# A change to a kernel

A Trainium2 kernel in raw Bass. Each change is traced through the code before it is run; then its result is given, and at the end why.

## The inputs

From the reference program:

~~~python
D_MODEL = 1024
BATCH = 1
SEQ = 512
DEPTH = 1
GRID_W = 64
CTX_LEN = 256
D_MIX = D_MODEL
GLA_WIDTH = D_MIX // 2
GLA_HEADS = 4
GLA_DV = GLA_WIDTH // GLA_HEADS
GLA_DK = GLA_DV // 2
GLA_QK = GLA_HEADS * GLA_DK
GLA_LOWRANK = 16
GLA_TAU = 16.0
GLA_CHUNK = 64
SC_WIDTH = D_MIX - GLA_WIDTH
D_FF = 2816
EPS = 1e-6
COL_K = 0
COL_V = COL_K + GLA_QK
COL_AF = COL_V + GLA_WIDTH
COL_AB = COL_AF + GLA_LOWRANK
COL_Q = COL_AB + GLA_LOWRANK
COL_OG = COL_Q + GLA_QK
COL_SB = COL_OG + GLA_WIDTH
COL_SC = COL_SB + SC_WIDTH
COL_SX = COL_SC + SC_WIDTH
D_IN = COL_SX + SC_WIDTH
POOL_WINDOWS = (2, 4, 8, 16)
N_POOL_GROUPS = len(POOL_WINDOWS)
POOL_WIDTH = D_MODEL
POOL_GROUP = POOL_WIDTH // N_POOL_GROUPS
HEAD_DIM = 64
N_Q_HEADS = D_MODEL // HEAD_DIM
N_KV_HEADS = 2
GQA_GROUP = N_Q_HEADS // N_KV_HEADS
WINDOW = 128
BLOCK = 128
ROPE_DIM = HEAD_DIM // 4
ROPE_THETA = 500000.0
Q_WIDTH = N_Q_HEADS * HEAD_DIM
KV_WIDTH = N_KV_HEADS * HEAD_DIM
CONV_WIDTH = 3
def setup_inputs(seed=0):
    out = dict(first_inputs(seed))
    for name, value in second_inputs(seed + 1).items():
        if name != "x":
            out[name + "_2"] = value
    return out
def setup_inputs(seed=0):
    import zlib
    import numpy as np
    out = dict(_drawn_inputs(seed))
    spreads = {}
    factors = {'b_af': 3.888,
     'b_ab': 5.084,
     'g_head': 3.786,
     'b_sc': 8.0,
     'b_cf': 8.0,
     'attn_norm_2': 2.886,
     'b_gate_2': 3.86,
     'q_norm_2': 8.0,
     'k_norm_2': 8.0,
     'sinks_2': 52.571,
     'conv_b_2': 5.133,
     'ffn_norm_2': 3.351}
    for name, (base, spread) in spreads.items():
        noise = np.random.default_rng([zlib.crc32(name.encode()), seed]).standard_normal(out[name].shape)
        drawn = base * np.exp(spread * noise) if base else spread * noise
        out[name] = jnp.asarray(drawn.astype(out[name].dtype))
    for name, factor in factors.items():
        out[name] = (out[name] * factor).astype(out[name].dtype)
    return out
~~~

## The kernel

This version passes the check below. Parts that the changes do not touch are left out, as marked.

~~~python
import concourse.bass as bass
from concourse import mybir
from contextlib import ExitStack
import numpy as np
F32 = mybir.dt.float32
F32R = mybir.dt.float32r
I32 = mybir.dt.int32
ALU = mybir.AluOpType
ACT = mybir.ActivationFunctionType
AX = mybir.AxisListType
P = 128
D = 1024
T = 512
TC = 256
KT = D // P
EPS = 1e-6
GH, DK, DV = 4, 64, 128
TAU = 16.0
CHUNKS = T // P
ALL_CHUNKS = (T + TC) // P
FF = 2816
FT = FF // P
GRID = 64
ROWS = T // GRID
QH, HD = 16, 64
KV = 2
# ... lines 27 to 81 left out
    same = lambda n: (i[:, None] // n) == (i[None, :] // n)
# ... lines 83 to 91 left out
class Order:
    def __init__(self, engine, semaphore):
        self.engine, self.semaphore, self.count, self.loop = engine, semaphore, 0, None
# ... lines 95 to 97 left out
    def wait(self):
        self.engine.wait_ge(self.semaphore, self.count if self.loop is None else self.loop[0] * self.loop[1] + self.count)
# ... lines 100 to 103 left out
        self.count, self.loop = self.base + self.loop[1] * self.turns, None
def build_program(nc, a, out):
# ... lines 106 to 123 left out
    small = sb("small", [P, 96])
# ... lines 125 to 134 left out
    dec = sb("dec", [P, GH, ALL_CHUNKS])
# ... lines 136 to 138 left out
    head_root, head_rinv = sb("head_root", [P, CHUNKS, GH]), sb("head_rinv", [P, CHUNKS, GH])
# ... lines 140 to 148 left out
    N = region(14, [("norm_sq", [P, 2, T], F32), ("norm_acc", [P, T], F32), ("norm_root", [P, T], F32),
                    ("norm_rinv", [P, T], F32), ("norm_t", [P, 2, T], F32)],
               [("g_e", [P, 2, T], F32), ("g_z", [P, 2, T], F32), ("g_att", [P, T], F32), ("g_qe", [P, T], F32),
# ... lines 152 to 154 left out
    M = {}
    with ExitStack() as mix1:
# ... lines 157 to 159 left out
        M |= region(44, [("ada_first", [P, 5, KT, 2 * P], F32), ("cond_wide", [P, KT, 32], F32)],
                    [("p1", [P, GH, T], F32), ("p2", [P, GH, T], F32), ("G", [P, ALL_CHUNKS, 512], F32),
                     ("SS", [P, CHUNKS, 512], F32), ("ada", [P, 2, 2, 512], F32)],
                    [("yg_hi", [P, 4, T], F32R), ("yg_lo", [P, 4, T], F32R), ("og", [P, GH, T], F32)])
        M |= region(2, [("ada_acc_0", [P, 512], F32)])
        M |= region(24, [("x_tok", [P, ALL_CHUNKS, D], F32)],
                    [("v_tok", [P, ALL_CHUNKS, 512], F32), ("B", [P, GH, T + TC], F32)],
                    [("mo", [P, KT, T], F32)])
        M |= region(8, [("ctxT", [P, KT, TC], F32)], [("k_ctx", [P, GH, TC], F32), ("s_tmp", [P, 512], F32)], [("oT", [P, GH, T], F32)])
# ... lines 169 to 184 left out
                    [("scores_sb", [P, 8, 2 * P], F32)])
        scope.pop()
    sb("region_mixers_and_ffn", [P, 96 * 256])
    norm_sq, norm_acc, norm_root, norm_rinv, norm_t, g_e, g_z, g_att, g_qe, ada_acc_1, kd, v2, pt_sb, share = N.values()
    hc_hi, hc_lo, ys_hi, ys_lo, p1, p2, yg_hi, yg_lo = (M[k] for k in (
        "hc_hi", "hc_lo", "ys_hi", "ys_lo", "p1", "p2", "yg_hi", "yg_lo"))
    x_tok, v_tok, B, mo, G, og, SS, ctxT, k_ctx, s_tmp, oT, ada = (M[k] for k in (
        "x_tok", "v_tok", "B", "mo", "G", "og", "SS", "ctxT", "k_ctx", "s_tmp", "oT", "ada"))
    ada_first, cond_wide = M["ada_first"], M["cond_wide"]
    par_rows, cond_rows, al, gw, c_sc, c_p, c_acc = (M[k] for k in ("par_rows", "cond_rows", "al", "gw", "c_sc", "c_p", "c_acc"))
    f_hi, f_lo, f_acc, f_act = (M[k] for k in ("f_hi", "f_lo", "f_acc", "f_act"))
    ada_acc = (M["ada_acc_0"], ada_acc_1) * 3 + (norm_root, norm_rinv)
    pl_hi, pl_lo, y2_hi, y2_lo, ya, qkv, rinv_2, ga, squares2, qT, kT, pw, rot, scores_sb = (M[k] for k in (
        "pl_hi", "pl_lo", "y2_hi", "y2_lo", "ya", "qkv", "rinv_2", "ga", "squares2", "qT", "kT", "pw", "rot", "scores_sb"))
    ps = ctx.enter_context(nc.psum_tensor("ps", [P, 8, 512], F32))
    def const(name, n=1, rows=P):
        return cst[0:rows, CONST[name]:CONST[name] + n]
# ... lines 202 to 204 left out
    def taken(step):
        return 2 * step + 2 + (step + 1) // LV
    TURN_BANKS = [0, 1, 6, 7, 0, 1, 6, 7, 0, 1, 6, 1, 6, 1]
    PAIR_ORDER = [4, 5, 6, 7, 0, 1, 2, 3]
    PAIR_BANKS = {4: 2, 5: 2, 6: 4, 7: 4, 0: 5, 1: 2, 2: 4, 3: 1}
# ... lines 210 to 215 stand in the diff
                  ("conv_w_2_a", 0, 88, row("conv_w_2")[0:88, :]), ("conv_w_2_b", 0, 44, row("conv_w_2")[88:132, :])]
    PAR_DMAS = len(PAR_LOADS)
    sems = {}
    def S(name):
        if name not in sems:
            sems[name] = ctx.enter_context(nc.semaphore(name))
        return sems[name]
    def columns(w, first):
        return lambda i: (w[0:D, bass.ds(first + P * i, P)].rearrange("(k p) m -> p k m", p=P), KT)
    def rows(w, first, n):
# ... lines 226 to 237 left out
    PHASES = [
        ("low", 1, 1, columns(w_in, COL_AF)), ("k", 2, 1, columns(w_in, COL_K)), ("q", 2, 1, columns(w_in, COL_Q)),
        ("v", 4, 1, rows(w_in, COL_V, 2)),
        ("branch", 16, 4, [columns(w_in, c) for c in (COL_OG, COL_SB, COL_SC, COL_SX)]),
        ("out_s", 4, 1, quarters(a["w_out"], 4 * P)), ("out_g", 4, 1, quarters(a["w_out"], 0)),
        ("up", 44, 2, [columns(a["w_up"], 0), columns(a["w_up"], FF)]),
        ("down", DOWN_UNITS, 1, down_pieces(a["w_down"])),
        ("q2a", 4, 1, rows(w_in2, COL2_Q, 2)), ("q2b", 4, 1, rows(w_in2, COL2_Q + 512, 2)),
        ("kv2", 2, 1, rows(w_in2, COL2_KV, 4)),
        ("pool", 4, 1, columns(w_in2, 0)), ("gp_first", 2, 1, columns(w_in2, COL2_GP)),
        ("pool_late", 4, 1, columns(w_in2, 4 * P)), ("gp_early", EARLY - 2, 1, columns(w_in2, COL2_GP + 2 * P)),
        ("wpool", 2, 1, rows(a["w_pool_2"], 0, 4)), ("gp", 8 - EARLY, 1, columns(w_in2, COL2_GP + EARLY * P)),
# ... lines 250 to 254 left out
    FIRST, at = {}, 0
    for name, n, _, _ in PHASES:
        FIRST[name] = at
        at += n
    UNITS = at
# ... lines 260 to 263 left out
    PIECE_SLOTS, DOWN_SLOTS, DOWN_FIRST = 5, 2, 24
    ada_loaded = [S(f"ada_loaded_{s}") for s in range(PIECE_SLOTS)]
    def ada_place(n):
        if n < DOWN_FIRST:
            s = n % PIECE_SLOTS
            return (ada[:, s, :, :] if s < 2 else v_tok[:, 2 * (s - 2):2 * (s - 2) + 2, :]), ada_loaded[s], n // PIECE_SLOTS + 1
        n -= DOWN_FIRST
        s = n % DOWN_SLOTS
        return (f_acc, f_act)[s][:, :, :], ada_first_loaded[3 + s], 1 + n // DOWN_SLOTS + 1
    def load_ada(engine, n):
        chunk, k = n // 4, 2 * (n % 4)
        place, loaded, _ = ada_place(n)
        engine.dma_start(place, a["w_ada"][k * P:(k + 2) * P, 2048 + 512 * chunk:2560 + 512 * chunk]
                         .rearrange("(k p) m -> p k m", p=P)).then_inc(loaded, 16)
    def pieces_after(u):
        first = {3: 0, 4: 5, 5: 9, 6: 9, 7: 13, 8: 21, 9: DOWN_FIRST}
        return range(first[u], first[u + 1]) if u in first and u + 1 in first else ()
    def load_par_rows(engine, half):
        engine.wait_ge(S("rows_cleared"), 1)
        for name, first, n, src in PAR_LOADS[half::2]:
            r = PAR[name] + first
            engine.dma_start(par_rows[r % P:r % P + n, r // P, :], src).then_inc(S("par_loaded"), 16)
# ... lines 286 to 300 left out
    MIX_BANKS = [0, 1, 2, 3, 7, 4, 5, 6]
    KEPT = MIX_BANKS.index(7)
    HEAD_PARTS = [slice(0, QH // 2), slice(QH // 2, QH), slice(QH, NQK)]
# ... lines 304 to 327 left out
    def _(sp):
        def load_unit(u, slot, source):
            src, n = source
# ... lines 331 to 333 left out
            sp.dma_start(raw[:, slot, 0:used].rearrange("p (k m) -> p k m", k=n), src).then_inc(raw_loaded[slot], 16)
# ... lines 335 to 340 left out
        for i, n in enumerate(PAIR_ORDER):
# ... lines 342 to 347 left out
            elif i == 5:
                sp.dma_start(x_tok[:, CHUNKS:, :], a["ctx"].rearrange("(t p) d -> p t d", p=P)).then_inc(S("ctx_loaded"), 16)
            elif i == 6:
                load_unit(1, 1, columns(w_in, COL_K)(0))
        for name, n, period, source in PHASES:
# ... lines 353 to 357 left out
            if u0 + n <= FIRST["out_s"]:
                for i in range(n):
# ... lines 360 to 363 left out
                    for n_piece in pieces_after(u0 + i):
                        if n_piece >= PIECE_SLOTS:
                            sp.wait_ge(S("ada_added"), 2 * (n_piece - PIECE_SLOTS) + 2)
# ... lines 367 to 386 left out
        for n, (k0, k1, t0, t1) in enumerate(OUT_GROUPS):
            sp.wait_ge(S("result_copied"), n + 1)
            cols = slice(k0 * P, k1 * P)
# ... lines 390 to 393 left out
    def _(pool):
# ... lines 395 to 414 left out
        def residual_odd():
            for m in range(1, KT, 2):
                pool.wait_ge(S("branch_normed"), m + 1)
                pool.tensor_tensor(xT[:, m, :], xT[:, m, :], norm_t[:, 1, :], ALU.add).then_inc(S("x_ready_pool"), 1)
# ... lines 419 to 430 left out
    def _(pe):
# ... lines 432 to 437 left out
        def channels(dst, slot, hi, lo, tiles=range(KT), first=0, last=KT - 1):
# ... lines 439 to 446 left out
        def two_units(u, i, banks, before=lambda at: None):
# ... lines 448 to 469 left out
        def ada_sum(chunk):
            pe.wait_ge(S("ada_added"), 8 * chunk + 8)
# ... lines 472 to 503 left out
        def turn_inputs(ns):
            for n in ns:
# ... lines 506 to 515 left out
                for r in range(4):
                    if n < 8:
                        src = x_tok[:, r, n * P:(n + 1) * P]
                    elif n < 10:
                        if r == 3:
                            continue
                        src = par_rows[:, 3 * (n - 8) + r, :]
                    else:
                        k = 2 * (n - 10) + r // 2
                        src = x_tok[:, CHUNKS + r % 2, k * P:(k + 1) * P]
# ... lines 526 to 613 left out
        pe.wait_ge(S("gate_min"), ALL_CHUNKS)
        for i in range(4):
            u = FIRST["v"] + i
            wait_unit(u)
            for kk in range(2):
                k = 2 * i + kk
                for t in range(ALL_CHUNKS):
                    if i == kk == 0 and t in (0, 4):
                        pe.wait_ge(S("proj_copied"), 4 if t == 0 else 12)
                    hi, lo, tt = (h_hi, h_lo, t) if t < CHUNKS else (hc_hi, hc_lo, t - CHUNKS)
# ... lines 624 to 630 left out
        def branch(tile, part):
            n, half = part // 2, part % 2
            u = FIRST["branch"] + 4 * tile + n
            if half == 0:
# ... lines 635 to 637 left out
                elif n == 0:
                    pe.wait_ge(S("sums_copied"), ALL_CHUNKS)
# ... lines 640 to 654 left out
        def states(n, c):
# ... lines 656 to 658 left out
            keys = (g_qe, g_att)[n % 2]
# ... lines 660 to 665 left out
        pe.wait_ge(S("v_copied"), ALL_CHUNKS)
        turn_keys(0)
        for n, c in enumerate(STATE_ORDER):
            if n + 1 < ALL_CHUNKS:
# ... lines 670 to 672 left out
        def level(c, n):
# ... lines 674 to 679 left out
            else:
                pe.wait_ge(S("state_read"), ALL_CHUNKS)
            for h in range(GH):
                for bank, at, half_at in ((4, 0, 1), (5, DK, 0)):
                    zh = z[at:at + DK, h, :]
# ... lines 685 to 687 left out
        def diagonal(c):
            if c >= 1:
                pe.wait_ge(S("head_scaled"), c)
            for h in range(GH):
                mm = nc.tensor.matmul(ps[:, 6, h * P:(h + 1) * P], p2[0:DK, h, c * P:(c + 1) * P],
                                      p1[0:DK, h, c * P:(c + 1) * P], start=True, stop=True)
            mm.then_inc(S("diag_mm"), 1)
        def outputs(c):
            pe.wait_ge(S("att_taken"), taken(LV * c + LV - 1))
            pe.wait_ge(S("qe_ready"), 2 * (c + 1))
            pe.wait_ge(S("states_done"), CHUNKS)
# ... lines 699 to 705 stand in the diff
            for h in range(GH):
                mm = nc.tensor.matmul(ps[:, 6, h:h + 1], c_sc[:, h * P:(h + 1) * P], const("head_mean"), start=True, stop=True)
            mm.then_inc(S("o_ss"), 1)
        def head_spread(c):
            pe.wait_ge(S("o_inverted"), c + 1)
# ... lines 711 to 714 left out
        def out_tile(name, m, hi, lo, ready):
# ... lines 716 to 719 left out
            for k in range(4):
                if m == 0:
                    pe.wait_ge(S("y_ready"), ready + k + 1)
                at = k * 256 + (m % 2) * P
                mm = triple(ps[:, MIX_BANKS[m], :], w_hi[:, u % 2, at:at + P], w_lo[:, u % 2, at:at + P],
# ... lines 725 to 729 left out
        for c in range(CHUNKS):
            for n in range(LV):
                level(c, n)
                if c < CHUNKS - 1:
                    branch(c + 1, n)
                elif n >= 2:
                    if n == 2:
                        pe.wait_ge(S("branch_act"), 2 * CHUNKS)
                        pe.wait_ge(S("branch_dve"), 3 * CHUNKS)
# ... lines 739 to 745 left out
            if c < CHUNKS - 1:
# ... lines 747 to 749 left out
        head_sums(CHUNKS - 1)
        out_tile("out_s", 6, ys_hi, ys_lo, 0)
        head_spread(CHUNKS - 1)
        pe.wait_ge(S("head_scaled"), CHUNKS)
# ... lines 754 to 760 left out
        def ffn(i, up, down, modulation, between):
            base, f = FT * i, FIRST[up]
# ... lines 763 to 782 left out
            g = FIRST[down]
# ... lines 784 to 804 left out
        def token_units(name, n_k, width, bank, first_wait, after=lambda i: None):
# ... lines 806 to 838 left out
        def turn_heads(n):
# ... lines 840 to 843 left out
            for r in range(4):
                src = qkv[:, n // 2, (4 * (n % 2) + r) * P:(4 * (n % 2) + r + 1) * P] if n < 8 else \
# ... lines 846 to 870 left out
        for i in range(2):
            u = FIRST["wpool"] + i
            wait_unit(u)
            for n in range(4):
# ... lines 875 to 878 left out
                for kk in range(2):
                    at = ((g % 2) * 2 + kk) * 256 + m * P
# ... lines 881 to 885 left out
        def scores(s):
# ... lines 887 to 892 left out
            for i in range(4):
                h = 4 * g + i
                rows = slice((h % 2) * HD, (h % 2) * HD + HD)
                dst = ps[:, 2 + i % 2, (i // 2) * 256 + (0 if n else P):(i // 2) * 256 + 256]
# ... lines 897 to 899 left out
        def turn_probs(s):
# ... lines 901 to 906 left out
            for i in range(4):
                if i == 2 and s >= 2 and s % 2 == 0:
                    pe.wait_ge(S("share_copied"), s // 2)
                for half in halves(n):
                    at = (i % 2) * 256 + half * P
# ... lines 912 to 915 left out
        def weigh(s):
# ... lines 917 to 920 left out
            at = (2 * g % 4) * P
# ... lines 922 to 990 left out
    def _(act):
        order = Order(act, S("scalar_order"))
        def activate(*args, **kw):
            return nc.scalar.activation(*args, **kw)
        act.dma_start(cst[:, 0:P], a["consts"][:, 0:P]).then_inc(S("consts_loaded"), 16)
        act.dma_start(cst[:, P:], a["consts"][:, P:]).then_inc(S("consts_loaded"), 16)
        def square(k, m, src, wait, n=T):
            wait(m)
            acc, buffers = squares_of(k)
            dst = buffers[:, m % 2, 0:n]
# ... lines 1001 to 1007 left out
            elif m == 0:
                if k >= 2:
                    act.wait_ge(S("norm_ss"), k)
                dst = acc[:, 0:n]
            elif m >= 3:
                act.wait_ge(S("norm_added"), added(k, m - 2))
            activate(dst, src(m), ACT.Square).then_inc(S("norm_squared"), 1)
        def load_sqrt(i):
            activate(small[:, 82 + i:83 + i], const("one"), ACT.Sqrt).then_inc(S("sqrt_loaded"), 1)
# ... lines 1017 to 1022 left out
        def shifted(i, m, dst, shift, n=T):
            act.wait_ge(S("norm_scaled"), KT * i + m + 1)
            activate(dst[:, m, :], normed(m)[:, 0:n], ACT.Identity, bias=shift(m)).then_inc(S("h_hi_ready"), 1)
# ... lines 1026 to 1068 left out
        def copy_k(j):
            act.wait_ge(S("units_done"), FIRST["k"] + j + 1)
            bank = 2 - 2 * j
            for i in range(2):
                activate(p2[0:DK, 2 * j + i, :], ps[i * DK:(i + 1) * DK, bank, :], ACT.Copy).then_inc(S("proj_copied"), 1)
                activate(k_ctx[0:DK, 2 * j + i, :], ps[i * DK:(i + 1) * DK, bank + 1, 0:TC], ACT.Copy).then_inc(S("proj_copied"), 1)
# ... lines 1075 to 1088 left out
        act.wait_ge(S("gate_abs"), ALL_CHUNKS)
        for f, kw in ((ACT.Exp, {"scale": -1.0}), (ACT.Ln, {"bias": const("one")})):
            for i in range(2):
                ins = activate(G[:, 3 * i:3 * i + 3, :], G[:, 3 * i:3 * i + 3, :], f, **kw)
                if f == ACT.Exp:
                    order.done(ins)
                else:
                    ins.then_inc(S("gate_log"), 1)
# ... lines 1097 to 1102 left out
        for j in range(2):
            act.wait_ge(S("units_done"), FIRST["q"] + j + 1)
            for i in range(2):
                activate(p1[0:DK, 2 * j + i, :], ps[i * DK:(i + 1) * DK, 6 + j, :], ACT.Copy, scale=DK ** -0.5)\
                    .then_inc(S("proj_copied"), 1)
        act.wait_ge(S("gate_done"), 2)
        def key_decay(n):
            act.wait_ge(S("ke_offset"), n + 1)
            e = g_e[:, n % 2, :]
            activate(e, e, ACT.Exp, scale=-1.0 / TAU).then_inc(S("ke_decay"), 1)
        for n in range(ALL_CHUNKS):
# ... lines 1114 to 1116 left out
                key_decay(1)
        act.wait_ge(S("units_done"), FIRST["v"] + 4)
        act.wait_ge(S("ada_added"), 2 * DOWN_FIRST)
        for c in range(ALL_CHUNKS):
            activate(v_tok[:, c, :], ps[:, 2 + c, :], ACT.Copy).then_inc(S("v_copied"), 1)
        for n in range(ALL_CHUNKS):
# ... lines 1123 to 1130 stand in the diff
            activate((g_qe, g_att)[n % 2][:, :], ps[:, 4 + 3 * (n % 2), :], ACT.Copy).then_inc(S("ket_copied"), 1)
        def exp_level(step):
            if step >= LV * CHUNKS:
                return
            act.wait_ge(S("offset_ready"), step + 1)
            e = g_e[:, step % 2, :].rearrange("p (g s t) -> p g s t", s=2, t=LEVELS[step % LV])
# ... lines 1137 to 1139 left out
            activate(decay[:, :, 1, :], e[:, :, 1, :], ACT.Exp, scale=const("sign")).then_inc(S("e_ready"), 1)
            activate(decay[:, :, 0, :], e[:, :, 0, :], ACT.Exp, scale=const("nsign")).then_inc(S("e_ready"), 1)
        def query_decay(c):
            if c == 0:
                act.wait_ge(S("state_mm"), ALL_CHUNKS)
            else:
                act.wait_ge(S("outputs_mm"), c)
            activate(g_qe[:, :].rearrange("p (h t) -> p h t", h=GH), B[:, :, c * P:(c + 1) * P], ACT.Exp,
                     scale=1.0 / TAU).then_inc(S("qe_decay"), 1)
        def branch_in(i):
            u = FIRST["branch"] + 4 * i
            act.wait_ge(S("units_done"), u + 1)
            activate(og[:, i, :], ps[:, 0, :], ACT.Tanh, scale=0.5).then_inc(S("branch_act"), 1)
# ... lines 1153 to 1158 left out
        def branch_center(i):
# ... lines 1160 to 1162 left out
            activate(c_acc[:, :], c_p[:, :], ACT.Identity, scale=column("w_sc", 4 + i), bias=column("b_sc", i))\
# ... lines 1164 to 1171 left out
        def head_square(c):
            act.wait_ge(S("o_copied"), c + 1)
            act.wait_ge(S("branch_dve"), 3 * min(c + 1, CHUNKS - 1) + 1)
            if c == CHUNKS - 1:
# ... lines 1176 to 1182 left out
        for c in range(CHUNKS):
# ... lines 1184 to 1198 left out
        copy_output(CHUNKS - 1)
        head_square(CHUNKS - 1)
        head_roots(CHUNKS - 1)
# ... lines 1202 to 1210 left out
        def copy_rinv(k, dst):
            act.wait_ge(S("rinv_spread"), {2: 1, 5: 2, 6: 3}[k])
            activate(dst, ps[:, stat_bank(k), :], ACT.Copy).then_inc(S("rinv_ready"), 1)
# ... lines 1214 to 1223 left out
        def ffn_pair(i, up, j, s, n):
            if i == 0:
                act.wait_ge(S("units_done"), j * 2 + (FIRST[up] + 1))
# ... lines 1227 to 1229 left out
            activate(f_acc[:, s, :], ps[:, 2 * s, :] if i == 0 else norm_t[:, s, :], ACT.Identity,
                     scale=column("w_cf_a", j + 4 * FT) if i == 0 else column("conv_w_2_b", j),
# ... lines 1232 to 1243 left out
        def ffn(i, up):
            with act.Fori(0, FT // 2) as turn:
                activate(small[:, 84 + i:85 + i], const("one"), ACT.Silu).then_inc(S("silu_loaded"), 1)
# ... lines 1247 to 1250 left out
        for n in range(DOWN_FIRST, ADA_PIECES):
            if n >= DOWN_FIRST + DOWN_SLOTS:
                act.wait_ge(S("ada_added"), 2 * (n - DOWN_SLOTS) + 2)
# ... lines 1254 to 1256 left out
        activate(trig[:, 5, :], trig[:, 3, :], ACT.Sin, scale=-1.0, bias=const("half_pi")).then_inc(S("sines_ready"), 1)
        load_sqrt(0)
        post_squares(4, lambda m: act.wait_ge(*down_ready("down", m)), mo2, lambda m: (m + 7) % 8)
        for m in range(KT):
            act.wait_ge(*x_done(1, m))
            activate(h_hi[:, m, :], xT[:, m, :], ACT.Copy, scale=column("attn_norm_2", m)).then_inc(S("h_hi_ready"), 1)
        for m in range(KT):
            square(5, m, lambda m: xT[:, m, :], lambda m: act.wait_ge(*x_done(1, m)))
        def head_squares(i):
            cols = HEAD_PARTS[i]
            cols = slice(cols.start * HD, cols.stop * HD)
            for t in range(BLOCKS):
                act.wait_ge(S("qkv_copied"), 4 * i + t + 1 if i < 2 else 2 * t + 9)
                activate(squares2[:, t, cols], qkv[:, t, cols], ACT.Square).then_inc(S("qk_squared"), 1)
        def head_part_roots(i):
            act.wait_ge(S("qk_summed"), i + 1)
            act.wait_ge(S("head_eps_ready"), 1)
            for t in range(BLOCKS):
                v = small[:, t * NQK + HEAD_PARTS[i].start:t * NQK + HEAD_PARTS[i].stop]
                activate(v, v, ACT.Sqrt, bias=head_eps[:, t:t + 1], scale=1.0 / HD).then_inc(S("qk_rooted"), 1)
        for n, (name, cols) in enumerate((("q2a", slice(0, 512)), ("q2b", slice(512, 1024)))):
            act.wait_ge(S("units_done"), FIRST[name] + 4)
            for t in range(BLOCKS):
                activate(qkv[:, t, cols], ps[:, 4 * n + t, :], ACT.Copy).then_inc(S("qkv_copied"), 1)
# ... lines 1281 to 1287 left out
        for t in range(BLOCKS):
            activate(qkv[:, t, 1024:1152], ps[:, t, 0:P], ACT.Copy).then_inc(S("qkv_copied"), 1)
            activate(v2[:, t, :], ps[:, t, P:2 * P], ACT.Copy, scale=token_rinv[:, 5, t:t + 1]).then_inc(S("qkv_copied"), 1)
# ... lines 1291 to 1296 left out
        def gate(s):
            act.wait_ge(S("gate_scaled"), s + 1)
            activate(ga[:, s % 8, :], ga[:, s % 8, :], ACT.Tanh, scale=0.5, bias=half_gate_bias[:, s:s + 1]).then_inc(S("gate_tanh"), 1)
# ... lines 1300 to 1331 left out
        def probs(s):
# ... lines 1333 to 1335 left out
            for i in range(4):
                t = scores_sb[:, (s % 2) * 4 + i, keys]
                activate(t, t, ACT.Exp, bias=stat(s, 1)[:, i:i + 1], accum_out=stat(s, 2)[:, i:i + 1]).then_inc(S("probs_ready"), 1)
            if s % 2:
                act.wait_ge(S("sink_offset"), s // 2 + 1)
                part = att_stat[:, n % 2, 3, 8 * (s // 2 % 2):8 * (s // 2 % 2) + 8]
                activate(part, part, ACT.Exp).then_inc(S("sink_part"), 1)
# ... lines 1343 to 1373 left out
        for m in range(KT):
            act.wait_ge(*x_done(2, m))
            activate(h_hi[:, m, :], xT[:, m, :], ACT.Copy, scale=column("ffn_norm_2", m)).then_inc(S("h_hi_ready"), 1)
# ... lines 1377 to 1386 left out
    def _(dve):
        order = Order(dve, S("vector_order"))
        vec = nc.vector
        vec.memset(cond_wide[:, :, :], 0.0).then_inc(S("cond_cleared"), 1)
        vec.memset(par_rows[:, :, :], 0.0).then_inc(S("rows_cleared"), 1)
        vec.memset(small[:, 80:81], 0.0).then_inc(S("f_hi_ready"), 2)
        vec.memset(small[:, 81:82], 0.0).then_inc(S("f_ready"), 2)
        def turned_out(n):
            dve.wait_ge(S("turned"), n + 1)
            bank = TURN_BANKS[n]
            if n < 8:
                dst, src = xT[:, n, :], ps[:, bank, :]
            else:
                dst, src = par[:, 3 * (n - 8) * P:3 * (n - 7) * P], ps[:, bank, 0:3 * P]
            vec.tensor_copy(dst, src).then_inc(S("turned_out"), 1)
# ... lines 1402 to 1406 left out
        def add_square(k, m, n):
# ... lines 1408 to 1411 left out
            vec.tensor_tensor(acc[:, 0:n], acc[:, 0:n], buffers[:, m % 2, 0:n], ALU.add).then_inc(S("norm_added"), 1)
# ... lines 1413 to 1425 left out
        def low_part(i, m, hi, lo, shift, n=T):
# ... lines 1427 to 1429 left out
            vec.scalar_tensor_tensor(lo[:, m, :], normed(m)[:, 0:n], shift(m), hi[:, m, :].bitcast(F32),
                                     ALU.add, ALU.subtract).then_inc(S("h_ready"), 1)
        def modulated(k, i, src, scale, shift, hi, lo, n=T):
# ... lines 1433 to 1452 left out
        for i in range(2):
            ins = vec.scalar_tensor_tensor(scale_in[:, i, :], mod[:, 8:16, i], 1.0, column("g_pre_mix", 0, KT), ALU.add, ALU.mult)
            if i == 0:
                order.done(ins)
        ins.then_inc(S("mod_ready"), 1)
# ... lines 1458 to 1462 left out
        for m in range(KT):
            if m % 2 == 0:
                dve.wait_ge(S("ada_turned"), m // 2 + 2)
                add_bias(slice(m, m + 2), ROW_BANKS[2 + m // 2]).then_inc(S("shift_ready"), 1)
# ... lines 1467 to 1474 left out
        gate_min = B[:, :, :].rearrange("p h t -> p (h t)").rearrange("p (c n) -> p c n", c=ALL_CHUNKS)
        def ada_piece(n):
            place, loaded, turns = ada_place(n)
            dve.wait_ge(loaded, 16 * turns)
            chunk = n // 4
            acc = ada_acc[chunk][:, :]
            if n % 4 == 0 and 2 <= chunk < 6:
                dve.wait_ge(S("ada_out"), chunk - 1)
            for kk in range(2):
                k = 2 * (n % 4) + kk
                w, s = place[:, kk, :], cond[:, k, 0:1]
                if k == 0:
                    ins = vec.tensor_scalar(acc, w, s, None, ALU.mult)
                else:
                    dve.wait_ge(S("ada_added"), 2 * n + kk)
                    ins = vec.scalar_tensor_tensor(acc, w, s, acc, ALU.mult, ALU.add)
                ins.then_inc(S("ada_added"), 1)
        def late_bias(chunks, bank):
            dve.wait_ge(S("ada_out"), chunks.stop)
            cols = slice(4 * chunks.start, 4 * chunks.stop)
            order.done(vec.tensor_tensor(mod[:, 16 + cols.start:16 + cols.stop, 0], ps[:, bank, cols],
                                         column("b_ada", 16 + cols.start, cols.stop - cols.start), ALU.add))
            order.wait()
        def late_modulation():
            late_bias(slice(0, 6), 1)
            order.done(vec.tensor_tensor(gate_out[:, 0, :], mod[:, 16:24, 0], column("g_post_mix", 0, KT), ALU.mult))
            vec.scalar_tensor_tensor(scale_in[:, 2, :], mod[:, 32:40, 0], 1.0, column("g_pre_ffn", 0, KT), ALU.add, ALU.mult)\
                .then_inc(S("mod_ready"), 1)
        def ffn_gate():
            late_bias(slice(6, 8), 0)
            order.done(vec.tensor_tensor(gate_out[:, 1, :], mod[:, 40:48, 0], column("g_post_ffn", 0, KT), ALU.mult))
            order.wait()
        for c in range(ALL_CHUNKS):
# ... lines 1508 to 1511 left out
        vec.tensor_copy(p1[DK:P, :, :], p2[0:DK, :, :]).then_inc(S("p_copied"), 1)
        vec.tensor_copy(k_ctx[DK:P, :, :], k_ctx[0:DK, :, :]).then_inc(S("p_copied"), 1)
# ... lines 1514 to 1516 left out
        dve.wait_ge(S("gate_min"), ALL_CHUNKS)
        for i in range(2):
            dve.wait_ge(S("gate_log"), i + 1)
            cs = slice(3 * i, 3 * i + 3)
            vec.tensor_tensor(G[:, cs, :], gate_min[:, cs, :], G[:, cs, :], ALU.subtract).then_inc(S("gate_done"), 1)
        dve.wait_ge(S("proj_copied"), 12)
        vec.tensor_copy(p2[DK:P, :, :], p1[0:DK, :, :]).then_inc(S("p_copied"), 1)
        Bc = B[:, :, :].rearrange("p h (c t) -> p h c t", t=P)
        def ends(cs):
            order.done(vec.tensor_copy(dec[0:DK, :, cs], Bc[0:DK, :, cs, P - 1]))
            order.done(vec.tensor_copy(dec[DK:P, :, cs], Bc[DK:P, :, cs, 0]))
            order.wait()
        def ke_offset(n, c):
            if n >= 2:
                dve.wait_ge(S("ke_ready"), n - 1)
            vec.tensor_tensor(g_e[:, n % 2, :].rearrange("p (h t) -> p h t", h=GH), Bc[:, :, c, :],
                              dec[:, :, c:c + 1].broadcast_to([P, GH, P]), ALU.subtract).then_inc(S("ke_offset"), 1)
        def ke(n, c):
# ... lines 1535 to 1538 left out
            if c >= CHUNKS:
                ins = vec.tensor_tensor(z, e, k_ctx[:, :, (c - CHUNKS) * P:(c - CHUNKS + 1) * P], ALU.mult)
            else:
                vec.tensor_tensor(z[0:DK], e[0:DK], p2[0:DK, :, c * P:(c + 1) * P], ALU.mult)
                ins = vec.tensor_tensor(z[DK:P], e[DK:P], p1[DK:P, :, c * P:(c + 1) * P], ALU.mult)
            ins.then_inc(S("ke_ready"), 1)
# ... lines 1545 to 1551 stand in the diff
            ins.then_inc(S("state_read"), 1)
        for n in range(10, EARLY_KEYS):
            ada_piece(n)
        dve.wait_ge(S("p_copied"), 3)
        dve.wait_ge(S("sums_copied"), 2)
        ends(slice(CHUNKS, ALL_CHUNKS))
        ke_offset(0, STATE_ORDER[0])
        ke_offset(1, STATE_ORDER[1])
        ada_piece(EARLY_KEYS)
        ke(0, STATE_ORDER[0])
        ke(1, STATE_ORDER[1])
        for n in range(EARLY_KEYS + 1, DOWN_FIRST):
            ada_piece(n)
        dve.wait_ge(S("sums_copied"), ALL_CHUNKS)
        ends(slice(0, CHUNKS))
        late_modulation()
        for n, c in enumerate(STATE_ORDER):
            if 2 <= n + 1 < ALL_CHUNKS:
                ke_offset(n + 1, STATE_ORDER[n + 1])
            if n >= 2:
                ke(n, c)
            if n >= 1:
                keep_state(n - 1, STATE_ORDER[n - 1])
        keep_state(ALL_CHUNKS - 1, STATE_ORDER[-1])
        def view(t, c, n):
# ... lines 1577 to 1579 left out
        def offset(step):
            if step >= LV * CHUNKS:
# ... lines 1582 to 1590 left out
        def decayed(step):
            c, n = step // LV, step % LV
            dve.wait_ge(S("e_ready"), 2 * step + 2)
            for side, src in ((1, p1), (0, p2)):
                vec.tensor_tensor(flat(g_z[:, step % 2, :], n)[:, :, :, side, :], flat(ps[:, 7, :], n)[:, :, :, side, :],
                                  view(src, c, n)[:, :, :, side, :], ALU.mult).then_inc(S("z_ready"), 1)
        def take(step):
# ... lines 1598 to 1604 left out
            for bank, side in ((4, 1), (5, 0)):
                dst = flat(g_att[:, :], n)[:, :, :, side, :]
                src = ps[:, bank, 0:256].rearrange("p (h b t) -> p h b t", h=GH, t=half)
                if n == 0:
                    ins = vec.tensor_copy(dst, src)
                else:
                    m = masks[:, n - 1, :].rearrange("p (b s t) -> p b s t", s=2, t=half)[:, :, side, :]
                    ins = vec.copy_predicated(dst, m.unsqueeze(1).broadcast_to([P, GH, P // (2 * half), half]), src)
                ins.then_inc(S("att_taken"), 1)
            if n == LV - 1:
                dve.wait_ge(S("diag_mm"), c + 1)
                dve.wait_ge(S("att_taken"), taken(step) - 1)
                vec.copy_predicated(g_att[:, :].rearrange("p (h t) -> p h t", h=GH),
                                    masks[:, 6, :].unsqueeze(1).broadcast_to([P, GH, P]),
                                    ps[:, 6, :].rearrange("p (h t) -> p h t", h=GH)).then_inc(S("att_taken"), 1)
        def query_decayed(c):
            dve.wait_ge(S("qe_decay"), c + 1)
            q = g_qe[:, :].rearrange("p (h t) -> p h t", h=GH)
            vec.tensor_tensor(q[0:DK], q[0:DK], p1[0:DK, :, c * P:(c + 1) * P], ALU.mult).then_inc(S("qe_ready"), 1)
            vec.tensor_tensor(q[DK:P], q[DK:P], p2[DK:P, :, c * P:(c + 1) * P], ALU.mult).then_inc(S("qe_ready"), 1)
        def branch_product(i):
            dve.wait_ge(S("branch_act"), 2 * i + 2)
            dve.wait_ge(S("units_done"), FIRST["branch"] + 4 * i + 4)
            vec.tensor_tensor(c_p[:, :], c_sc[:, :], ps[:, 3, :], ALU.mult).then_inc(S("branch_dve"), 1)
            vec.scalar_tensor_tensor(og[:, i, :], og[:, i, :], 1.0, ps[:, 0, :], ALU.add, ALU.mult).then_inc(S("branch_dve"), 1)
        def branch_taps(i):
            dve.wait_ge(S("conv_center"), i + 1)
            acc, p = (t[:, :].rearrange("p (r c) -> p r c", c=GRID) for t in (c_acc, c_p))
            for tap, dst, src in ((0, acc[:, :, 1:], p[:, :, :-1]), (2, acc[:, :, :-1], p[:, :, 1:])):
                order.done(vec.scalar_tensor_tensor(dst, src, column("w_sc", 4 * tap + i), dst, ALU.mult, ALU.add))
# ... lines 1635 to 1647 left out
        def head_gate(last):
            tok = slice(T - P, T) if last else slice(0, T - P)
            dve.wait_ge(S("head_scaled"), CHUNKS if last else CHUNKS - 1)
            if not last:
                dve.wait_ge(S("branch_dve"), 3 * CHUNKS)
            vec.tensor_tensor(oT[:, :, tok], oT[:, :, tok], og[:, :, tok], ALU.mult).then_inc(S("head_gated"), 1)
        dve.wait_ge(S("state_read"), ALL_CHUNKS)
# ... lines 1655 to 1673 stand in the diff
                step = LV * c + n
                if step:
                    decayed(step)
                offset(step + 2)
                if step >= 1:
# ... lines 1679 to 1691 left out
                if c == 0 and 2 <= n < 2 + CHUNKS:
                    if n > 2:
                        dve.wait_ge(S("states_done"), n - 2)
                    advance_states(n - 2)
                if n == 5 and c == CHUNKS - 1:
                    head_gate(False)
        take(LV * CHUNKS - 1)
        head_invert(CHUNKS - 1)
        head_scale(CHUNKS - 1)
# ... lines 1701 to 1704 left out
        def gated_residual(k, r, gate, mo_tile, hs):
# ... lines 1706 to 1709 left out
            for m in range(KT + 1):
                if m < KT:
                    if m >= 2:
                        dve.wait_ge(*x_done(r, m - 2))
                    src = mo_tile if m == KEPT else ps[:, MIX_BANKS[m], :]
                    vec.scalar_tensor_tensor(norm_t[:, m % 2, :], src, gate_out[:, gate, m:m + 1], norm_rinv[:, :],
                                             ALU.mult, ALU.mult).then_inc(S("branch_normed"), 1)
                if m % 2:
                    dve.wait_ge(S("branch_normed"), KT * r + m)
                    vec.tensor_tensor(xT[:, m - 1, :], xT[:, m - 1, :], norm_t[:, (m - 1) % 2, :], ALU.add)\
# ... lines 1720 to 1726 left out
        def ffn_pair(i, up, j, s, n):
            acc = f_acc[:, s, :]
            if i == 1:
                for half, dst in ((0, norm_t[:, s, :]), (1, norm_sq[:, s, :])):
                    dve.wait_ge(S("units_done"), j * 2 + (FIRST[up] + 1 + half))
                    vec.tensor_tensor(dst, ps[:, 2 * s + half, :], norm_rinv[:, :], ALU.mult).then_inc(S("up_scaled"), 1)
            dve.wait_ge(S("centered"), n + 1)
            if i == 0:
# ... lines 1735 to 1737 left out
                for dr, dc in taps:
                    cut = lambda d, n: (slice(max(0, 1 - d), n - max(0, d - 1)), slice(max(0, d - 1), n - max(0, 1 - d)))
# ... lines 1740 to 1742 left out
                    ins = vec.scalar_tensor_tensor(a2[:, ro, co], u[:, ri, ci], w, a2[:, ro, co], ALU.mult, ALU.add)
                    if (dr, dc) != taps[-1]:
                        order.done(ins)
                        order.wait()
                ins.then_inc(S("taps_done"), 1)
            else:
                for src, dst, first, sem in ((norm_t, acc, 0, "taps_done"), (norm_sq, f_act[:, s, :], FT, None)):
                    if first:
                        dve.wait_ge(S("centered_val"), n + 1 - FT)
                    for tap, d in ((1, 1), (0, 2)):
                        ins = vec.scalar_tensor_tensor(dst[:, d:], src[:, s, 0:T - d], column("conv_w_2_a", j + (tap * 2 * FT + first)),
                                                       dst[:, d:], ALU.mult, ALU.add)
                        if tap == 0 and sem:
                            ins.then_inc(S(sem), 1)
                        else:
                            order.done(ins)
                            order.wait()
            dve.wait_ge(S("silu_done"), n + 1)
            if i == 0:
                dve.wait_ge(S("units_done"), j * 2 + (FIRST[up] + 2))
# ... lines 1763 to 1807 left out
        for m in range(KT):
# ... lines 1809 to 1814 left out
            vec.tensor_tensor(xT[:, m, :], xT[:, m, :], norm_t[:, m % 2, :], ALU.add).then_inc(S("x_ready"), 1)
# ... lines 1816 to 1821 left out
        def head_part(i):
# ... lines 1823 to 1827 left out
            vec.tensor_reduce(stat, heads(squares2[:, :, :])[:, :, hs, :], AX.X, ALU.add).then_inc(S("qk_summed"), 1)
# ... lines 1829 to 1843 left out
            vec.tensor_tensor(x2, x2, r1, ALU.add).then_inc(S("qk_ready"), 1)
# ... lines 1845 to 1847 left out
        for t in range(BLOCKS):
            kh = qkv[:, t, 1024:1152].rearrange("p (h e) -> p h e", e=HD)
            for i in range(2):
                ins = vec.tensor_copy(kd[:, t, :].rearrange("p (h i e) -> p h i e", h=KV, i=2)[:, :, i, :], kh)
        ins.then_inc(S("kd_ready"), 1)
# ... lines 1853 to 1895 left out
        def maxima(s):
# ... lines 1897 to 1902 left out
            for i in range(4):
                h = 4 * g + i
                at = (i // 2) * 256
                vec.tensor_tensor_reduce(scores_sb[:, (s % 2) * 4 + i, keys], ps[:, 2 + i % 2, at + keys.start:at + 256],
                                         cst[:, CONST["band"] + keys.start:CONST["band"] + 256], 1.0, sinks[:, h:h + 1],
                                         ALU.add, ALU.max, stat[:, 0, h:h + 1]).then_inc(S("scores_taken"), 1)
# ... lines 1909 to 1911 left out
            if g % 2:
                dve.wait_ge(S("max_negated"), s + 1)
                hs = slice(4 * g - 4, 4 * g + 4)
                vec.tensor_tensor(stat[:, 3, hs], sinks[:, hs], stat[:, 1, hs], ALU.add).then_inc(S("sink_offset"), 1)
# ... lines 1916 to 1928 left out
        def pool_gated(k):
            dve.wait_ge(S("gate_tanh"), k + 1)
            vec.scalar_tensor_tensor(ya[:, k, :], ga[:, k, :], 1.0, ya[:, k, :], ALU.add, ALU.mult).then_inc(S("pool_gated"), 1)
# ... lines 1932 to 1935 left out
        for s in range(STEPS):
# ... lines 1937 to 1954 left out
            if s == STEPS - 2:
                order.wait()
                dve.wait_ge(S("o_scaled"), 2 * BLOCKS - 1)
                attention_gated(slice(0, 4), slice(2 * P, T)).then_inc(S("y2_sum"), 1)
# ... lines 1959 to 1969 left out
        attention_gated(slice(4, KT), slice(3 * P, T)).then_inc(S("y2_sum"), 1)
        for k in range(4, KT):
            y2_low(k)
        for m in range(KT):
            dve.wait_ge(S("units_done"), FIRST["out2"] + m + 1)
            vec.tensor_tensor(xT[:, m, :], xT[:, m, :], ps[:, m, :], ALU.add).then_inc(S("x_ready"), 1)
# ... lines 1976 to 1981 left out
        for m in range(KT):
            dve.wait_ge(*down_ready("down2", m))
            vec.tensor_tensor(xT[:, m, :], xT[:, m, :], ps[:, (m + 7) % 8, :], ALU.add).then_inc(S("final_ready"), 1)
# ... lines 1985 to 2004 left out
~~~

## The check

Each version is built for the chip and then run in the instruction-level simulator with its race detector on. The run must end, and the outputs must be finite and agree with the reference within bounds. A version can fail by a data race, a semaphore race, a deadlock, NaN or inf, wrong values, a read of memory that it has not written, or a refusal by the build. The simulator fills memory that was never written with NaN and refuses most reads of bytes that still belong to an earlier tile.

## Change 1, to the kernel above

~~~diff
--- before.py
+++ after.py
@@ -210,6 +210,8 @@
     ROW_PARTS = [(2, 0, 512), (4, 0, 512), (5, 0, 256), (2, 256, 512), (4, 0, 256), (1, 256, 512)]
     ROW_BANKS = [3, 3, 5, 3, 4, 1]
     STATE_ORDER = [CHUNKS, CHUNKS + 1, 0, 1, 2, 3]
+    DECAY_PARTS = [(slice(0, DK), 0, CHUNKS + 1, 1), (slice(0, DK), 1, 0, CHUNKS - 1)]
+    DECAY_PARTS += [(slice(DK, P), n, CHUNKS - n, 1) for n in range(CHUNKS)]
     row = lambda name: a[name].rearrange("(r p) -> r p", p=P)
     PAR_LOADS = [(n, 0, c, row(n)) for n, c in PAR_ROWS if n and n[:-2] not in ("w_cf", "conv_w_2") and n not in ("c", "c_ctx")]
     PAR_LOADS += [("w_cf_a", 0, 110, row("w_cf")[0:110, :]), ("w_cf_b", 0, 88, row("w_cf")[110:198, :]),
@@ -699,7 +701,8 @@
             for h in range(GH):
                 cols = slice(h * P, (h + 1) * P)
                 nc.tensor.matmul(ps[:, 6, cols], v_tok[:, c, cols], g_att[:, cols], start=True, stop=False)
-                mm = nc.tensor.matmul(ps[:, 6, cols], SS[:, c, cols], g_qe[:, cols], start=False, stop=True)
+                nc.tensor.matmul(ps[:, 6, cols], SS[0:DK, c, cols], g_qe[0:DK, cols], start=False, stop=False)
+                mm = nc.tensor.matmul(ps[:, 6, cols], SS[DK:P, CHUNKS - 1 - c, cols], g_qe[DK:P, cols], start=False, stop=True)
             mm.then_inc(S("outputs_mm"), 1)
         def head_sums(c):
             pe.wait_ge(S("o_squared"), c + 1)
@@ -1123,8 +1126,10 @@
             if n >= 2:
                 key_decay(n)
             if n == ALL_CHUNKS - 1:
-                activate(small[:, 0:GH * ALL_CHUNKS].rearrange("p (h c) -> p h c", h=GH), dec[:, :, :], ACT.Exp,
-                         scale=1.0 / TAU).then_inc(S("decay_ready"), 1)
+                decays = small[:, 0:GH * CHUNKS].rearrange("p (h n) -> p h n", h=GH)
+                for rows, at, chunk, count in DECAY_PARTS:
+                    activate(decays[rows, :, at:at + count], dec[rows, :, chunk:chunk + count], ACT.Exp,
+                             scale=1.0 / TAU).then_inc(S("decay_ready"), 1)
             act.wait_ge(S("ke_turned"), n + 1)
             if n >= 2:
                 act.wait_ge(S("state_mm"), n - 1)
@@ -1545,7 +1550,7 @@
         def keep_state(n, c):
             dve.wait_ge(S("state_mm"), n + 1)
             fwd = {4: s_tmp[0:DK, :], 5: SS[0:DK, 0, :], 0: SS[0:DK, 1, :], 1: SS[0:DK, 2, :], 2: SS[0:DK, 3, :]}
-            bwd = {5: s_tmp[DK:P, :], 4: SS[DK:P, 3, :], 3: SS[DK:P, 2, :], 2: SS[DK:P, 1, :], 1: SS[DK:P, 0, :]}
+            bwd = {5: s_tmp[DK:P, :], 4: SS[DK:P, 0, :], 3: SS[DK:P, 1, :], 2: SS[DK:P, 2, :], 1: SS[DK:P, 3, :]}
             todo = ([(fwd[c], ps[0:DK, 5, :])] if c in fwd else []) + ([(bwd[c], ps[DK:P, 5, :])] if c in bwd else [])
             for dst, src in todo:
                 ins = vec.tensor_copy(dst, src)
@@ -1655,19 +1660,14 @@
         offset(0)
         offset(1)
         decayed(0)
-        dve.wait_ge(S("decay_ready"), 1)
-        def advance(rows, dst, src, c):
+        dve.wait_ge(S("decay_ready"), len(DECAY_PARTS))
+        def advance_states(n):
+            before = s_tmp[:, :] if n == 0 else SS[:, n - 1, :]
             for h in range(GH):
                 cols = slice(h * P, (h + 1) * P)
-                yield vec.scalar_tensor_tensor(dst[rows, cols], src[rows, cols],
-                                               small[rows, h * ALL_CHUNKS + c:h * ALL_CHUNKS + c + 1],
-                                               dst[rows, cols], ALU.mult, ALU.add)
-        up, down = slice(0, DK), slice(DK, P)
-        def advance_states(n):
-            steps = list(advance(up, SS[:, n, :], s_tmp if n == 0 else SS[:, n - 1, :], CHUNKS + 1 if n == 0 else n - 1))
-            m = CHUNKS - 1 - n
-            steps += advance(down, SS[:, m, :], s_tmp if n == 0 else SS[:, m + 1, :], CHUNKS if n == 0 else m + 1)
-            steps[-1].then_inc(S("states_done"), 1)
+                ins = vec.scalar_tensor_tensor(SS[:, n, cols], before[:, cols], small[:, h * CHUNKS + n:h * CHUNKS + n + 1],
+                                               SS[:, n, cols], ALU.mult, ALU.add)
+            ins.then_inc(S("states_done"), 1)
         dve.wait_ge(S("masks_loaded"), 16)
         for c in range(CHUNKS):
             for n in range(LV):
~~~

### Trace

1. The diff, hunk by hunk.
- Hunk 1 adds `DECAY_PARTS`, six entries (rows, at, chunk, count): (0:64,0,5,1), (0:64,1,0,3), (64:128,0,4,1), (64:128,1,3,1), (64:128,2,2,1), (64:128,3,1,1).
- Hunk 2, `outputs(c)` on TensorE: the matmul with `SS[:, c, cols]` becomes two matmuls of K=64 into `ps[:, 6, cols]`. One uses `SS[0:DK, c]` with `g_qe[0:DK]`. The other uses `SS[DK:P, 3-c]` with `g_qe[DK:P]` and carries `stop=True` and the `outputs_mm` increment.
- Hunk 3, ScalarE: one Exp into `small[:, 0:24]` becomes six Exps into `small[:, 0:16]`, viewed [P, 4, 4]; `decay_ready` receives 6 increments.
- Hunk 4, `keep_state`: the backward destinations in `SS[DK:P]` are reversed.
- Hunk 5, VectorE: the wait on `decay_ready` becomes 6; `advance_states(n)` works on all 128 partitions in 4 instructions and increments `states_done` once.

2. Decay indices. Do the new columns hold the old factors? Forward, the old chunk was `CHUNKS + 1 if n == 0 else n - 1`, giving 5, 0, 1, 2. The new column 0 takes `dec` chunk 5, and columns 1:4 take chunks 0:3. Backward, with m = 3-n, the old chunk was `CHUNKS if n == 0 else m + 1`, giving 4, 3, 2, 1. The new `CHUNKS - n` gives 4, 3, 2, 1. The reader `small[:, h*4+n]` matches the view `p (h n)` with n of size 4. All 16 columns of both halves are written: upper 1+3, lower 4×1.

3. Writers of `dec`. `ends` fills chunks 4:6 and then 0:4 on both halves, followed by `order.wait()`. The Exps stand at n == 5 after `key_decay(5)`, whose `act.wait_ge(S("ke_offset"), 6)` is met by `ke_offset(5, ...)`. That instruction comes after `ends(slice(0, CHUNKS))` and its wait on VectorE. The six Exps write disjoint bytes and start at partition 0 or 64 in both input and output. They are ordered behind `dec` by that wait.

4. `decay_ready`. Six increments come from one engine, and the only printed wait is for the full 6, so no partial count can satisfy it. No wait was removed with the old single activation.

5. State slots. Backward slot k now holds the state for chunk 3-k. `keep_state` for c=4 writes slot 0 (old 3), c=3 slot 1 (old 2), c=2 slot 2 (old 1), c=1 slot 3 (old 0). `s_tmp[DK:P]` still comes from c=5. For n=0, `SS[:,0] = s_tmp*decay + SS[:,0]`; the lower half is old slot 3 with factor 4. For n=3, the lower half is old slot 0 from old slot 1, with factor 1. `outputs(c)` reads lower slot 3-c, which is chunk c's state. Every half-slot is written once before `dve.wait_ge(S("state_read"), ALL_CHUNKS)`.

6. Chain on VectorE. `advance_states(n-2)` runs at n = 2..5, with `dve.wait_ge(S("states_done"), n - 2)` for n>2. At n=3 it waits for 1, then reads `SS[:,0]`; at n=5 it waits for 3, then reads `SS[:,2]`. The four instructions of a step touch disjoint columns, and the increment is on the last. All operands, the pointer scalar included, start at partition 0. `outputs` still waits for `states_done` ≥ 4.

7. Legality of the split operands. `SS[DK:P, ...]` and `g_qe[DK:P, ...]` both start at partition 64, so the stationary and moving operands agree on row tile 64. The output starts at partition 0 with M=128 and N=128 fp32, inside one bank. The Trainium skill, "TensorE: Matmul & The Clock Gate", allows tile positions at 0/32/64/96 that match the operands' start partitions. The shapes are legal.

8. Accumulation flags in bank 6. For h=0, `start=True` clears the bank's bits and writes columns 0:128; the next two matmuls add. For h=1, `start=True` clears the bits again after h=0's group is complete, and the data of columns 0:128 stays. Executed one after another, the sum equals the old K=128 product, split at row 64.

9. Neighbours on TensorE. Do the two new matmuls run one after another? For h=0 the queue holds three matmuls into `ps[:, 6, 0:128]`: K=128 on rows 0:128, K=64 on rows 0:64, and K=64 on rows 64:128. The second and third are different row tiles of one tiling mode. They write the same bank, the same four quadrants and the same 128 columns. No `wait_ge` and no increment stands between them; the only increment is `mm.then_inc(S("outputs_mm"), 1)` after the loop. The TensorE page states that matmuls start and end in program order, and also that matmuls on different row groups run concurrently, a few nanoseconds apart. Program order therefore does not separate their PSUM writes.

10. Consequence. The Trainium skill, "PSUM — Partial Sum Buffer", states that different row tiles cannot access one bank at the same time and that software must synchronise them. It reports error 1004 for two such writes into one bank and quadrant at 4 or more fp32 columns; here there are 128. This is a PSUM bank conflict, present at h = 0..3 of every chunk and first met at c=0, h=0.

11. Comparison with the printed row-tile code. In `level`, `for bank, at, half_at in ((4, 0, 1), (5, DK, 0))` sends rows 0:64 to bank 4 and rows 64:128 to bank 5. In `scores`, `rows` follows `h % 2` and the bank is `2 + i % 2`, so the tiles again use separate banks. `diagonal` uses only `[0:DK]` in bank 6. The new pair is the only printed place where both row tiles share a bank without a wait. The body of `states` is left out.

12. Remaining places. `small[:, 16:24]` is no longer written here; no printed line reads it before `qk_summed` writes, and the definition of that `stat` is left out. No allocation grows, and no semaphore is added. The ScalarE Exps add no waits, so no cycle arises.

13. Weighing. Steps 2 to 8 close: indices, counts and operands agree with the old version. Steps 9 and 10 leave one fault: two row tiles write bank 6 with nothing ordering them, on every trip of `outputs`. Whether the builder refuses this pattern before the run, the Trainium skill does not say. The forecast is a PSUM bank conflict reported as a data race at the third matmul of `outputs(0)`, h=0.

Verdict before the run: it fails with a data race (chance of passing: 22 in 100).

### Result

The version failed with a data race.

~~~text
PsumBankConflict: PSUM bank conflict (core 0): PE WRITE(ps) and the earlier PE WRITE(ps) both use PSUM bank 6, partitions 0-31, and nothing orders them: the earlier instruction is PE instruction #863 and engine PE is only synchronized with PE instructions through #837. PSUM collision: two Tensor Engine matmuls from different row tiles (stationary operands at SBUF partitions 0 and 64, tiling mode 64x128) write the same PSUM bank quadrant (partitions 0-127 and 0-127) without ordering. The PE array runs different row tiles of one tiling mode concurrently; on trn2 this is NRT error 1004 (PSUM_COLLISION) at 4 or more fp32 columns per matmul and silently wrong sums at 1-2 columns.
Prior Instruction I-1887 :  PE Matmult out=[dt.float32@ps_set+3072:[[4096, 128], [1, 128]]] in=[dt.float32@g_qe_set:[[512, 64], [1, 128]], dt.float32@SS_set:[[2048, 64], [1, 128]]] start_tensor_calc=False stop_tensor_calc=False tile_size=(64, 128) tile_position=(0, 0) 
Current Instruction I-1888 :  PE Matmult out=[dt.float32@ps_set+3072:[[4096, 128], [1, 128]]] in=[dt.float32@g_qe_set+32768:[[512, 64], [1, 128]], dt.float32@SS_set+132608:[[2048, 64], [1, 128]]] start_tensor_calc=False stop_tensor_calc=True tile_size=(64, 128) tile_position=(64, 0) 
  Fil
~~~

## Trying a fix

Steps 9 and 10 found this fault: I-1887 is the `SS[0:DK, ...]` matmul at tile (0, 0), I-1888 the `SS[DK:P, ...]` one at (64, 0), both in bank 6. Each row tile must wait for completion of the previous one, between heads too. The message is cut after "Fil".

~~~diff
--- before.py
+++ after.py
@@ -702,6 +702,10 @@
                 cols = slice(h * P, (h + 1) * P)
                 nc.tensor.matmul(ps[:, 6, cols], v_tok[:, c, cols], g_att[:, cols], start=True, stop=False)
-                nc.tensor.matmul(ps[:, 6, cols], SS[0:DK, c, cols], g_qe[0:DK, cols], start=False, stop=False)
-                mm = nc.tensor.matmul(ps[:, 6, cols], SS[DK:P, CHUNKS - 1 - c, cols], g_qe[DK:P, cols], start=False, stop=True)
+                for i, (part, slot) in enumerate(((slice(0, DK), c), (slice(DK, P), CHUNKS - 1 - c))):
+                    if h or i:
+                        pe.wait_ge(S("row_tile_mm"), (2 * GH - 1) * c + 2 * h + i)
+                    mm = nc.tensor.matmul(ps[:, 6, cols], SS[part, slot, cols], g_qe[part, cols], start=False, stop=i == 1)
+                    if h < GH - 1 or i == 0:
+                        mm.then_inc(S("row_tile_mm"), 1)
             mm.then_inc(S("outputs_mm"), 1)
         def head_sums(c):
~~~

Every row tile after the first of a chunk waits for all earlier ones: seven increments per chunk, waits for 7c + 1 to 7c + 7. The eighth matmul keeps only `outputs_mm`. Each wait counts increments already issued, so no cycle arises, and the start flags are unchanged. Risks are one added semaphore, the adjacency of K=128 and K=64 matmuls, and later faults in the reversed slots. Steps 2 to 8 make the last unlikely. Chance of passing: 86 in 100.

The patched version passed the check.

The run confirms that the waits on `row_tile_mm` clear the conflict inside each head and that the seven counts per chunk fit; it was not made on a chip. The patch cures the fault and keeps the whole change. It gives up the overlap of the two row tiles. The waits between heads, where a K=128 matmul stands in between, were not tested alone, so that "between heads too" is needed is not proven.

## Why change 1 failed

The deciding rule is in the Trainium skill, "PSUM — Partial Sum Buffer": different row tiles must not access one bank at the same time, and software must order them. Before the change a single matmul over all 128 partitions of `SS` and `g_qe` stood there, so no second row tile existed. A chip would be harmed: at 128 columns per matmul the page's case of 4 or more fp32 columns applies (not run).

The trace in hindsight. The forecast before the run was right, and steps 9 and 10 decided it. The open doubt of step 13 is settled: the build accepted the pattern and the simulator reported the conflict. Step 11's "only printed place" rests partly on the left-out matmul lines of `level` and `scores`; step 12 rests on the left-out `stat` of `head_part`. The trace named no second fault, and none showed. The patched version keeps `DECAY_PARTS`, the reversed `bwd` slots and the new `advance_states`, which supports steps 2 to 6 in the simulator. It also keeps the 64-row operands and the start flags, which supports steps 7 and 8. Between chunks the printed lines already give order: `query_decay` waits for `outputs_mm`, and `outputs` waits for `qe_ready`.

To carry over. When matmuls are on different row tiles, as after a K=128 matmul is split into pieces whose operands start at different partitions, check whether they write the same PSUM bank and quadrant with no wait between them, be it to the same columns or to others; TensorE program order does not separate different row tiles.
